# A change to a kernel

A Trainium2 kernel in raw Bass. Each change is traced through the code before it is run; then its result is given, and at the end why.

## The inputs

From the reference program:

~~~python
D_MODEL = 1024
BATCH = 1
SEQ = 256
DEPTH = 2
N_EVEN = (DEPTH + 1) // 2
N_ODD = DEPTH // 2
D_PLE = 256
D_FF = 2816
EPS = 1e-6
N_NORMS = 5
NEG_BIG = -1e30
F_MIN = 1e-6
LB_MAX = 0.999
A_HEADS = 8
A_HEAD_DIM = 64
A_WIDTH = A_HEADS * A_HEAD_DIM
A_CHUNK = 128
B_HEADS = 4
B_KEY_DIM = 128
B_VAL_DIM = 128
B_KW = B_HEADS * B_KEY_DIM
B_VW = B_HEADS * B_VAL_DIM
B_CHUNK = 64
EVEN_IN = 2 * A_WIDTH + 2 * B_KW + 2 * B_VW
EVEN_OUT = A_WIDTH + B_VW
C_HEADS = 8
C_NOPE = 128
C_ROPE = 64
C_V = 128
C_QK = C_NOPE + C_ROPE
Q_LORA = 384
KV_LORA = 256
ODD_IN = Q_LORA + KV_LORA + C_ROPE
ATTN_BLOCK = 128
ROPE_THETA = 10000.0
ATTN_SCALE = C_QK ** -0.5
DEPTH_2 = 1
ATTN_HEADS = 6
ATTN_HEAD_DIM = 64
ATTN_WIDTH = ATTN_HEADS * ATTN_HEAD_DIM
MOBA_BLOCK = 256
MOBA_TOPK = 3
MOBA_QUERY_CHUNK = 64
SSD_HEADS = 6
SSD_HEAD_DIM = 64
SSD_WIDTH = SSD_HEADS * SSD_HEAD_DIM
SSD_GROUPS = 2
SSD_STATE = 128
SSD_CONV = 4
SSD_CHUNK = 128
XBC_WIDTH = SSD_WIDTH + 2 * SSD_GROUPS * SSD_STATE
def setup_inputs(seed=0):
    out = dict(first_inputs(seed))
    for name, value in second_inputs(seed + 1).items():
        if name != "x":
            out[name + "_2"] = value
    return out
def setup_inputs(seed=0):
    import zlib
    import numpy as np
    out = dict(_drawn_inputs(seed))
    spreads = {}
    factors = {'gmlp_v_norm': 8.0,
     'gmlp_b_s': 8.0,
     'hgrn_out_norm': 8.0,
     'mla_q_a_norm': 8.0,
     'mla_kv_a_norm': 8.0,
     'mla_q_norm': 8.0,
     'mla_k_norm': 8.0,
     'conv_b_2': 7.12,
     'd_skip_2': 23.657,
     'ssd_norm_2': 15.111,
     'norm_ffn_2': 2.918,
     'norm_mix_2': 3.086,
     'dt_bias_2': 2.812,
     'a_log_2': 3.428,
     'pool_scale_2': 8.0}
    for name, (base, spread) in spreads.items():
        noise = np.random.default_rng([zlib.crc32(name.encode()), seed]).standard_normal(out[name].shape)
        drawn = base * np.exp(spread * noise) if base else spread * noise
        out[name] = __import__('jax').numpy.asarray(drawn.astype(out[name].dtype))
    for name, factor in factors.items():
        out[name] = (out[name] * factor).astype(out[name].dtype)
    return out
~~~

## The kernel

This version passes the check below. Parts that the changes do not touch are left out, as marked.

~~~python
import math
from contextlib import ExitStack
import concourse.bass as bass
from concourse import mybir
class Steps:
    def __init__(self, sem, names, calls=1):
        self.sem, self.names, self.calls, self.said = sem, names, calls, 0
    def after(self, name, call=0):
        return call * len(self.names) + self.names.index(name) + 1
    def done(self, instruction, name, call=0):
        self.said += 1
        assert self.said == self.after(name, call), (name, self.names[(self.said - 1) % len(self.names)])
        instruction.then_inc(self.sem, 1)
def build_block(nc, io, out):
    f32, f32r, i32 = mybir.dt.float32, mybir.dt.float32r, mybir.dt.int32
    ALU, ACT, AX = mybir.AluOpType, mybir.ActivationFunctionType, mybir.AxisListType
    P = 128
    T, D = io["x"].shape[1:]
    TT = T // P
    KT = D // P
# ... lines 21 to 28 left out
    PLAN = ["ffn", "even", "ffn", "ple", "ffn", "mla", "ffn", "ple", "hybrid", "ffn"]
# ... lines 30 to 48 left out
    with ExitStack() as stack:
# ... lines 50 to 59 left out
        hth = sb("hth", [P, KT, T], f32r)
        htl = sb("htl", [P, KT, T], f32r)
# ... lines 62 to 99 left out
        def bank(b, w=512):
            return ps[:, b, 0:w]
# ... lines 102 to 107 left out
        weights_used = sem("weights_used")
# ... lines 109 to 115 left out
        x_ready = sem("x_ready")
        half_ready = sem("half_ready")
# ... lines 118 to 122 left out
        cols_high = sem("cols_high")
# ... lines 124 to 171 left out
        def split_high(act, n):
            if n < 2:
                act.wait_ge(first_loaded[n], 32)
                nc.scalar.activation(first_part(wh, n, 0), first_part(raw, n, 0), ACT.Copy).then_inc(first_high, 1)
                act.wait_ge(raw_loaded[n], 32)
                nc.scalar.activation(first_part(wh, n, 1), first_part(raw, n, 1), ACT.Copy).then_inc(high_ready, 1)
# ... lines 178 to 206 left out
        def product(o, xh, xl, a, b, first, last):
            nc.tensor.matmul(o, xh, b, start=first, stop=False)
            nc.tensor.matmul(o, xh, a, start=False, stop=False)
            return nc.tensor.matmul(o, xl, a, start=False, stop=last)
        def by_rows(outs, k, n, kk, w, first, last, off=0, cols_n=None):
            c = cols_n or w
            a, b = wh[:, n % RING, kk * w + off:kk * w + off + c], wl[:, n % RING, kk * w + off:kk * w + off + c]
            for tt in range(TT):
                m = product(outs[tt], hth[:, k, tt * P:(tt + 1) * P], htl[:, k, tt * P:(tt + 1) * P], a, b, first, last)
            return m
        def by_columns(o, k, n, kk, w, off, first, last):
            c = kk * w + off
            a, b = high_of(n)[:, c:c + P], low_of(n)[:, c:c + P]
            nc.tensor.matmul(o, b, hth[:, k, :], start=first, stop=False)
            nc.tensor.matmul(o, a, hth[:, k, :], start=False, stop=False)
            return nc.tensor.matmul(o, a, htl[:, k, :], start=False, stop=last)
        def project_out(pe, s, c, n, by_halves=True, rest=None, order=(0, 1, 2, 3)):
            for j in range(4):
# ... lines 225 to 229 left out
                for i, (kk, half, tt) in enumerate(pieces):
                    k, at = 2 * order[j] + kk, kk * D + half * 512
                    m = product(bank(4 + 2 * tt + half), hth[:, k, tt * P:(tt + 1) * P], htl[:, k, tt * P:(tt + 1) * P],
                                wh[:, (n + j) % RING, at:at + 512], wl[:, (n + j) % RING, at:at + 512], j + kk == 0, j + kk == 4)
                    if j == 3 and i == 3:
                        m.then_inc(half_ready if by_halves else tile_ready, 1)
# ... lines 236 to 276 left out
        def turn_x(pe, s, b, to):
            if s == 0:
                pe.wait_ge(x_loaded, 16 * TT)
            else:
                pe.wait_ge(x_ready, 4 * (s - 1) + (3 + b // 2 if PLAN[s - 1] == "ple" else 2 * (b // 2 + 1)))
            turn_bank(b, KT, x, to)
        def turn_act(act, s, c, n_k, gain=None, banks=(0, 1, 2, 3), dst=None, part=None, order=(0, 1, 2, 3)):
            dst = hth if dst is None else dst
            for i in range(*(part or (0, (n_k + 1) // 2))):
                b = order[i]
                act.wait_ge(turned, bank_base[s][c] + i + 1)
                for k in range(2 * b, min(2 * b + 2, n_k)):
                    o = (k % 2) * T
                    g = 1.0 if gain is None else cols[:, gain + k:gain + k + 1]
                    m = nc.scalar.activation(dst[:, k, :], ps[:, banks[b], o:o + T], ACT.Copy, scale=g)
                m.then_inc(cols_high, 1)
        def turn_dve(dve, s, c, n_k, gain=None, banks=(0, 1, 2, 3), dst=None, dst_h=None, part=None, order=(0, 1, 2, 3)):
            dst = htl if dst is None else dst
            dst_h = hth if dst_h is None else dst_h
            for i in range(*(part or (0, (n_k + 1) // 2))):
                b = order[i]
                dve.wait_ge(cols_high, bank_base[s][c] + i + 1)
                for k in range(2 * b, min(2 * b + 2, n_k)):
                    o = (k % 2) * T
                    g = 1.0 if gain is None else cols[:, gain + k:gain + k + 1]
                    m = nc.vector.scalar_tensor_tensor(out=dst[:, k, :], in0=ps[:, banks[b], o:o + T], scalar=g,
                                                       in1=dst_h[:, k, :].bitcast(f32), op0=ALU.mult, op1=ALU.subtract)
                m.then_inc(cols_low, 1)
# ... lines 305 to 310 left out
        def turn_tile(pe, s, tt, u):
            pe.wait_ge(x_ready, 4 * (s - 1) + 2 * tt + u + 1)
# ... lines 313 to 315 left out
        def tile_act(act, s, tt, u, gain):
            act.wait_ge(turned, bank_base[s][0] + 2 * tt + u + 1)
            for k in range(4 * u, 4 * u + 4):
                m = nc.scalar.activation(hth[:, k, tt * P:(tt + 1) * P], tile_turned(tt, u, k), ACT.Copy,
                                         scale=cols[:, gain + k:gain + k + 1])
# ... lines 321 to 323 left out
        def tile_dve(dve, s, tt, u, gain):
            for k in range(4 * u, 4 * u + 4):
# ... lines 326 to 329 left out
                m = nc.vector.scalar_tensor_tensor(out=htl[:, k, tt * P:(tt + 1) * P], in0=tile_turned(tt, u, k),
                                                   scalar=cols[:, gain + k:gain + k + 1], in1=hth[:, k, tt * P:(tt + 1) * P].bitcast(f32),
# ... lines 332 to 342 left out
        def norm_act(act, s, gain, banks=(0, 1, 2, 3)):
            if s == 0:
                turn_act(act, s, 0, KT, gain, banks, part=(0, 1))
                act_ahead.through(act, 0)
                turn_act(act, s, 0, KT, gain, banks, part=(1, 3))
                act_ahead.through(act, 1)
                turn_act(act, s, 0, KT, gain, banks, part=(3, 4))
            elif gain is not None:
                turn_act(act, s, 0, KT, gain, banks, part=(0, 2))
                act_ahead.through(act, base[s] + 1)
                turn_act(act, s, 0, KT, gain, banks, part=(2, 4))
            if s == 0:
                act.wait_ge(x_loaded, 16 * TT)
            else:
                act.wait_ge(x_ready, 4 * s)
# ... lines 358 to 360 left out
        def norm_tiles_act(act, s, gain):
            for u in range(2):
                tile_act(act, s, 1, u, gain)
            nc.scalar.activation(xn[:, 1, :], x[:, 1, :], ACT.Square, scale=1 / math.sqrt(D),
                                 accum_out=mean_sq[:, 1:2]).then_inc(sq_ready, 1)
        def norm_pool(pool, s):
            for tt in range(TT):
                pool.wait_ge(sq_ready, TT * s + tt + 1)
# ... lines 369 to 374 stand in the diff
                dve_ahead.through(dve, 0)
                turn_dve(dve, s, 0, KT, gain, banks, part=(1, 3))
# ... lines 377 to 383 stand in the diff
            eng.wait_ge(rstd_ready, TT * (s + 1))
        def rms_diagonals(dve, s, r):
            rms(dve, s)
# ... lines 387 to 398 left out
        def add_result(dve, s, scale):
            following = base[s] + SLOTS_OF[PLAN[s]]
            dve_ahead.through(dve, following)
            for half in range(2):
                if half == 0:
                    dve.wait_ge(half_ready, len([p for p in PLAN[:s] if p != "ple"]) + 1)
                else:
                    dve.wait_ge(weights_used, base[s] + SLOTS_OF[PLAN[s]])
                for tt in range(TT):
# ... lines 408 to 413 stand in the diff
            d = w_down.rearrange("(k p) n -> p k n", p=P)
            def gate_up(slot, half, c0):
                v = raw_view(slot, 4, 2 * HC)
# ... lines 417 to 421 left out
            for j in range(2):
                if n == 0:
                    for i, (part, loaded) in enumerate(((slice(0, 2), first_loaded[j]), (slice(2, 4), raw_loaded[j]))):
                        for dst, src in gate_up(j, j, 0):
                            sp.dma_start(dst[:, part, :], src[:, part, :]).then_inc(loaded, 16)
# ... lines 427 to 439 left out
        def ffn_pe(pe, n, s, f):
            def gate_up(place, k, b=0):
                m = by_rows([bank(b), bank(b + 1)], k, place, k % 4, 2 * HC, k == 0, k == KT - 1)
                if k % 4 == 3:
                    m.then_inc(weights_used, 1)
            def down(place, first, last, halfway=None):
# ... lines 446 to 449 left out
                for i, (kk, tt, half) in enumerate(pieces):
                    at = kk * D + half * 512
                    m = product(bank(4 + 2 * tt + half), h[:, tt, kk * P:(kk + 1) * P], l[:, tt, kk * P:(kk + 1) * P],
# ... lines 453 to 456 left out
                    elif last and i == 3:
                        m.then_inc(half_ready, 1)
# ... lines 459 to 461 left out
            def turn_product(b=2):
                for tt in range(TT):
                    for kk in range(2):
                        at = tt * HC + kk * P
# ... lines 466 to 473 stand in the diff
                for b in range(4):
                    if s == 0 and b % 2 == 0:
                        for _ in range(8 if b == 0 else 0):
# ... lines 477 to 483 left out
                    if b == 0 and s > 0:
                        turn_x(pe, s, 2, FFN_BANKS[2])
                        turn_x(pe, s, 3, FFN_BANKS[3])
            def first_by_tiles(pe):
                for tt in range(TT):
                    for u in range(2):
                        take_slot(pe, n + u)
                        for kk in range(4):
                            k, at = 4 * u + kk, kk * 2 * HC
                            tile_by(pe, s, tt, k)
                            m = product(bank(tt), hth[:, k, tt * P:(tt + 1) * P], htl[:, k, tt * P:(tt + 1) * P],
                                        high_of(n + u)[:, at:at + 2 * HC], low_of(n + u)[:, at:at + 2 * HC], k == 0, k == KT - 1)
# ... lines 496 to 543 left out
        def ffn_act(act, n, s, f):
# ... lines 545 to 555 left out
            def high(c):
                act.wait_ge(blocks_moved, c * 16 + f * (NCH - 2) * 16)
                nc.scalar.activation(prod_tiles(prod_h), moved_tiles, ACT.Copy).then_inc(prod_high, 1)
            def high_turned(i, b, to):
                act.wait_ge(prod_turned, 2 * f + i)
                nc.scalar.activation(to[:, :, :], bank(b).rearrange("p (t k) -> p t k", t=TT), ACT.Copy)\
                  .then_inc(prod_high, 1)
            def split(c, j):
# ... lines 564 to 566 left out
                nc.scalar.activation(wh[:, r, :], raw[:, r, :], ACT.Copy).then_inc(high_ready, 1)
            if after_ple(s):
                norm_tiles_act(act, s, FFN_GAIN[f])
            else:
                norm_act(act, s, FFN_GAIN[f], FFN_BANKS)
# ... lines 572 to 598 left out
            if s + 1 in ple_of:
                turn_act(act, s + 1, 0, 2, dst=p_high, banks=(3,))
            act_ahead.before(act, n + FFN_SLOTS - 1)
        def ffn_dve(dve, n, s, f):
# ... lines 603 to 612 left out
            def low(c):
                dve.wait_ge(prod_high, c + (f * NCH + 1))
                nc.vector.tensor_tensor(prod_tiles(prod_l), moved_tiles, prod_tiles(prod_h).bitcast(f32),
                                        ALU.subtract).then_inc(prod_low, 1)
# ... lines 617 to 625 left out
            if after_ple(s):
                for u in range(2):
                    tile_dve(dve, s, 1, u, FFN_GAIN[f])
            else:
                norm_dve(dve, s, FFN_GAIN[f], FFN_BANKS)
# ... lines 631 to 656 left out
        FFN_BANKS = (2, 3, 4, 6)
# ... lines 658 to 660 left out
        FFN_GAIN = [GAINS, GAINS + 2 * KT, GAINS + 5 * KT, GAINS + 7 * KT, FFN2]
        fs = {s: PLAN[:s].count("ffn") for s in range(len(PLAN))}
# ... lines 663 to 742 left out
        def ple_act(act, s, l):
# ... lines 744 to 751 left out
            def part(tt, half):
# ... lines 753 to 760 left out
            def squares(tt, half):
                act.wait_ge(ple_vector.sem, ple_vector.after(f"product{tt}{half}", l))
# ... lines 763 to 791 left out
        def ple_dve(dve, s, l):
# ... lines 793 to 801 left out
            def gain(tt):
                for half in range(2):
                    o = slice(half * 512, (half + 1) * 512)
                    dve.wait_ge(ple_vector.sem, ple_vector.after(f"product{tt}{half}", l))
                    ple_vector.done(nc.vector.tensor_tensor(gained[:, tt, o], xn[:, tt, o], gain_row[:, o], ALU.mult), f"gained{tt}{half}", l)
            def add(tt):
                dve.wait_ge(ple_rstd.sem, ple_rstd.after(f"rstd{tt}", l))
                dve.wait_ge(ple_vector.sem, ple_vector.after(f"gained{tt}1", l))
                for half in range(2):
                    o = slice(half * 512, (half + 1) * 512)
                    nc.vector.scalar_tensor_tensor(out=x[:, tt, o], in0=gained[:, tt, o], scalar=ple_rs[:, tt:tt + 1],
                                                   in1=x[:, tt, o], op0=ALU.mult, op1=ALU.add).then_inc(x_ready, 1)
# ... lines 814 to 896 left out
        def even_pe(pe, s):
# ... lines 898 to 909 left out
            for b in range(4):
                turn_x(pe, s, b, b)
# ... lines 912 to 957 left out
            def under_g(k):
# ... lines 959 to 967 left out
                if k == 5:
# ... lines 969 to 971 left out
                    turn_bank(0, KT, xn, TURN_BANKS[0])
                    turn_bank(1, KT, xn, TURN_BANKS[1])
# ... lines 974 to 992 left out
            def out_piece(k, tt, half):
                r, at = (n + 12 + k // 2) % RING, (k % 2) * D + half * 512
                return product(bank(4 + 2 * tt + half), hth[:, k, tt * P:(tt + 1) * P], htl[:, k, tt * P:(tt + 1) * P],
                               wh[:, r, at:at + 512], wl[:, r, at:at + 512], k == 0, k == KT - 1)
# ... lines 997 to 1000 left out
            out_piece(0, 0, 0)
            turned_by(pe, s, 1, 2)
            out_piece(0, 0, 1)
            output(1)
            pe.wait_ge(EV_ACT.sem, EV_ACT.after("g"))
            for tt, k in ((1, 0), (0, 1), (1, 1)):
                for half in range(2):
                    m = out_piece(k, tt, half)
            m.then_inc(weights_used, 1)
            for j in range(1, 4):
                take_slot(pe, n + 12 + j)
                turned_by(pe, s, 1, j + 1)
                pieces = [(kk, half, tt) for kk in range(2) for half in range(2) for tt in range(TT)]
# ... lines 1014 to 1019 stand in the diff
                        turn_bank(2, KT, xn, TURN_BANKS[2])
                        turn_bank(3, KT, xn, TURN_BANKS[3])
                    if j == 3 and i == 3:
                        m.then_inc(half_ready, 1)
                m.then_inc(weights_used, 1)
        def even_act(act, s):
            n = base[s]
            act.wait_ge(x_ready, 4 * (s - 1))
            act.dma_start(e_w, io["gmlp_w_s"][0].rearrange("h t s -> t h s")).then_inc(w_loaded, 16)
            norm_act(act, s, GAINS + KT)
# ... lines 1030 to 1050 left out
            EV_ACT.done(scaled_rows(e_v, 4, ACT.Copy), "v")
# ... lines 1052 to 1055 left out
            EV_ACT.done(nc.scalar.activation(e_wt, ps[:, 2:4, :], ACT.Copy), "w_cols")
            act_ahead.through(act, n + 10)
            act.wait_ge(EV_PE.sem, EV_PE.after("keys_turned"))
            EV_ACT.done(nc.scalar.activation(e_keys, ps[:, 1:3, :], ACT.Copy), "keys")
# ... lines 1060 to 1063 left out
            turn_act(act, s, 1, KT, part=(0, 2), banks=TURN_BANKS)
# ... lines 1065 to 1067 left out
            for tt in range(TT):
                act.wait_ge(EV_PE.sem, EV_PE.after(f"o{tt}"))
                EV_ACT.done(nc.scalar.activation(e_o[:, tt, :], bank(2 + tt), ACT.Copy), f"o_copied{tt}")
# ... lines 1071 to 1074 left out
            turn_act(act, s, 1, KT, part=(2, 4), banks=TURN_BANKS)
# ... lines 1076 to 1096 left out
        def even_dve(dve, s):
            n = base[s]
            norm_dve(dve, s, GAINS + KT)
# ... lines 1100 to 1213 left out
        MH, NOPE, ROPE, QL, KVL = 8, 128, 64, 384, 256
# ... lines 1215 to 1220 left out
        m_k = ar(TT * MH * NOPE, "p (t h d) -> p t h d", t=TT, h=MH)
        m_krot = ar(TT * MH * ROPE, "p (t h d) -> p t h d", t=TT, h=MH)
        m_v = ar(TT * MH * NOPE, "p (t h d) -> p t h d", t=TT, h=MH)
        m_qt = ar(MH * T, "p (h t) -> p h t", h=MH)
        m_kt = ar(MH * T, "p (h t) -> p h t", h=MH)
        m_qrt = ar(MH // 2 * T, "p (h t) -> p h t", h=MH // 2)
        m_krt = ar(MH // 2 * T, "p (h t) -> p h t", h=MH // 2)
# ... lines 1228 to 1234 left out
        m_ss = ar(2 * TT * MH, "p (a t h) -> p a t h", a=2, t=TT)
        m_rs = ar(2 * TT * MH, "p (a t h) -> p a t h", a=2, t=TT)
# ... lines 1237 to 1245 left out
        m_ksq = xn[:, :, :].rearrange("p t (h d) -> p t h d", h=MH)
        ML_PE = Steps(sem("mla_pe"), ["k_turned0", "k_rope_turned0", "q_turned0", "scores0", "scores1", "q_turned1", "k_turned1",
# ... lines 1248 to 1250 left out
                      + [v for h in range(3, MH) for v in [f"turned{h}", f"rows_turned{h - 1}"] + [f"scores{h + 2}"] * (h + 2 < MH)
                         + [f"output{h}"]] + [f"rows_turned{MH - 1}"])
        ML_ACT = Steps(sem("mla_act"), ["sin", "c0", "c_sq_q", "c1", "c_sq_kv", "q0", "q_sq0", "k0", "k_sq0", "v0", "v1", "q1", "k_sq1",
                                        "q_sq1", "k_cols0", "q_cols0", "q2", "q_sq2", "q_cols1", "probs0", "q3", "probs1", "columns0",
                                        "k_cols1", "q_cols2", "q_cols3", "columns1", "row_high0", "probs2", "q_sq3"]
                       + [v for h in range(2, MH) for v in [f"columns{h}", f"row_high{h - 1}"] + [f"probs{h + 1}"] * (h + 1 < MH)]
                       + [f"row_high{MH - 1}"])
        ML_DVE = Steps(sem("mla_dve"), ["angles", "k_rotated", "q_rope0", "q_squares0", "k_squares0", "k_scaled0", "k_rope0", "k1",
# ... lines 1259 to 1262 left out
                       + [v for h in range(3, MH) for v in [f"row_low{h - 1}"] + [f"max{h + 2}"] * (h + 2 < MH) + [f"rows{h}"]]
                       + [f"row_low{MH - 1}"])
# ... lines 1265 to 1284 left out
        def mla_pe(pe, s):
# ... lines 1286 to 1290 left out
            for b in range(4):
                turn_x(pe, s, b, b)
            rows_product(pe, n, [bank(4), bank(5)], first_of=s)
            take_slot(pe, n + 2)
            for k in range(KT):
                m = by_rows([bank(6, 192), bank(7, 192)], k, n + 2, k, 192, k == 0, k == KT - 1)
# ... lines 1297 to 1324 left out
            def turn_k(g, banks, rope_bank):
                after_dve(f"k_scaled{g}")
                for h in range(4 * g, 4 * g + 4):
                    for tt in range(TT):
                        at = (h % 2) * T + tt * P
                        m = nc.tensor.transpose(ps[:, banks[h % 4 // 2], at:at + P], m_k[:, tt, h, :], ident[:, :])
# ... lines 1331 to 1376 left out
                m = nc.tensor.matmul(ps[:, 1, P:2 * P], m_probs_t[:, 2 * P:3 * P], m_v[:, 1, h, :], start=False, stop=True)
                ML_PE.done(m, f"output{h}")
            def turn_rows(h):
                after_dve(f"rows{h}")
# ... lines 1381 to 1399 stand in the diff
            after_act("q1")
            q_product(2, n + 7)
            after_act("q_cols0")
# ... lines 1403 to 1422 left out
            for h in range(2, MH):
# ... lines 1424 to 1427 left out
                else:
                    turn_rows(h - 1)
                    if h + 2 < MH:
                        scores(h + 2)
                out_product(h - 2, 0)
# ... lines 1433 to 1441 stand in the diff
                act.wait_ge(ML_PE.sem, ML_PE.after(name))
            norm_act(act, s, GAINS + (5 + 1) * KT)
            rms(act, s)
# ... lines 1445 to 1448 left out
            ML_ACT.done(scaled_rows(m_c[:, :, 0:512], 4, ACT.Copy), "c0")
            turn_act(act, s, 1, 5, QA, banks=(0, 1, 6), part=(0, 2))
# ... lines 1451 to 1459 left out
            scaled_rows(m_c[:, :, 512:640], 6, ACT.Copy, 128)
            for tt in range(TT):
                m = nc.scalar.activation(m_kr[:, tt, :], ps[:, 6 + tt, 128:192], ACT.Copy, scale=rstd[:, tt:tt + 1])
# ... lines 1463 to 1466 left out
            turn_act(act, s, 1, 5, QA, banks=(0, 1, 6), part=(2, 3))
            def q_rows(c):
                act.wait_ge(weights_used, n + 4 if c == 0 else n + 6 + c)
                for tt in range(TT):
                    m = nc.scalar.activation(m_q[:, tt, 2 * c:2 * c + 2, :], ps[:, Q_BANKS[c] + tt, 0:384].rearrange("p (h d) -> p h d", h=2),
                                             ACT.Copy, scale=m_crs[:, tt:tt + 1])
# ... lines 1473 to 1487 left out
            for tt in range(TT):
                m = nc.scalar.activation(m_k[:, tt, 0:4, :], kv(0)[:, tt, :, 0:NOPE], ACT.Copy, scale=m_crs[:, TT + tt:TT + tt + 1])
# ... lines 1490 to 1492 left out
            for tt in range(TT):
                m = nc.scalar.activation(m_v[:, tt, 0:4, :], kv(0)[:, tt, :, NOPE:2 * NOPE], ACT.Copy, scale=m_crs[:, TT + tt:TT + tt + 1])
# ... lines 1495 to 1497 left out
            for dst, part in ((m_k, slice(0, NOPE)), (m_v, slice(NOPE, 2 * NOPE))):
                m = nc.scalar.activation(dst[:, 0, 4:8, :], kv(4)[:, 0, :, part], ACT.Copy, scale=m_crs[:, TT:TT + 1])
# ... lines 1500 to 1506 left out
            def k_cols(g, b0, b1):
                after_pe(f"k_turned{g}")
                for j, b in enumerate((b0, b1)):
                    m = nc.scalar.activation(m_kt[:, 4 * g + 2 * j:4 * g + 2 * j + 2, :].rearrange("p h t -> p (h t)"), bank(b), ACT.Copy,
                                             scale=cols[:, KN:KN + 1])
                ML_ACT.done(m, f"k_cols{g}")
            def q_cols(c, b):
                after_pe(f"q_turned{min(c, 2)}")
                ML_ACT.done(nc.scalar.activation(m_qt[:, 2 * c:2 * c + 2, :].rearrange("p h t -> p (h t)"), bank(b), ACT.Copy,
# ... lines 1516 to 1522 left out
            def columns(h):
# ... lines 1524 to 1526 left out
                ML_ACT.done(nc.scalar.activation(m_probs_t, bank(0, 3 * P), ACT.Copy), f"columns{h}")
            def row_high(h):
                after_pe(f"rows_turned{h}")
                ML_ACT.done(nc.scalar.activation(hth[:, h, :], ps[:, 1, T:2 * T], ACT.Copy), f"row_high{h}")
# ... lines 1531 to 1548 left out
            for h in range(2, MH):
                columns(h)
                row_high(h - 1)
                if h + 1 < MH:
# ... lines 1553 to 1556 left out
            row_high(MH - 1)
# ... lines 1558 to 1580 left out
        def mla_dve(dve, s):
# ... lines 1582 to 1586 left out
            norm_dve(dve, s, GAINS + (5 + 1) * KT)
# ... lines 1588 to 1597 left out
            rest, part = 2 * math.pi, 6.28125
            for _ in range(3):
                dve_link(dve, nc.vector.scalar_tensor_tensor(out=m_ang, in0=m_n, scalar=-part, in1=m_ang, op0=ALU.mult, op1=ALU.add))
                rest -= part
                part = math.ldexp(round(math.ldexp(rest, 20)), -20) if _ == 0 else rest
# ... lines 1603 to 1718 left out
            for h in range(3, MH):
                row_low(h - 1)
                if h + 2 < MH:
# ... lines 1722 to 1726 left out
            row_low(MH - 1)
# ... lines 1728 to 1773 left out
        HA_ACT = Steps(sem("hyb_attn_act"), ["probs0", "columns0", "probs1", "columns1", "probs2", "columns2", "row_high0", "probs3",
                                             "columns3", "probs4", "columns4", "row_high1", "probs5", "columns5", "ssd_high",
                                             "rest_high"])
        HA_DVE = Steps(sem("hyb_attn_dve"), ["max0", "max1", "max2", "rows0", "max3", "rows1", "y_squares", "max4", "row_low0", "rows2",
                                             "max5", "rows3", "row_low1", "rows4", "y_rows", "rows5", "ssd_low", "rest_low"])
# ... lines 1779 to 1789 left out
        def hybrid_pe(pe, s):
            n = base[s]
            for b in range(4):
                turn_x(pe, s, b, b)
# ... lines 1794 to 1846 left out
            def turn_qk(ks, banks, name):
                for i, k in enumerate(ks):
                    for tt in range(TT):
                        at = (i % 2) * T + tt * P
                        m = nc.tensor.transpose(ps[:, banks[i // 2], at:at + P], h_u[:, tt, k * P:(k + 1) * P], ident[:, :])
# ... lines 1852 to 1874 left out
            turn_qk((4, 5), (2,), "k_turned")
            pe.wait_ge(HY_DVE.sem, HY_DVE.after("pool_low"))
            for g in range(SG):
                c = slice(g * SR * SD, (g + 1) * SR * SD)
# ... lines 1879 to 1887 stand in the diff
            def attn_scores(h):
                for qt in range(TT):
                    c0, w = qt * P, (qt + 1) * P
                    m = nc.tensor.matmul(ps[:, h % 2, c0:c0 + w], hyb_q(h, 0)[:, qt * P:(qt + 1) * P], hyb_q(h, 1)[:, 0:w],
                                         start=True, stop=True)
                HA_PE.done(m, f"scores{h}")
            def attn_turn(h):
                pe.wait_ge(HA_ACT.sem, HA_ACT.after(f"probs{h}"))
# ... lines 1896 to 1898 left out
            def attn_output(h):
                pe.wait_ge(HA_ACT.sem, HA_ACT.after(f"columns{h}"))
                if h in (2, 4):
                    pe.wait_ge(HA_DVE.sem, HA_DVE.after(f"row_low{h // 2 - 1}"))
                elif h > 0:
                    pe.wait_ge(HA_DVE.sem, HA_DVE.after(f"rows{h - 1}"))
# ... lines 1905 to 1911 left out
            def attn_rows(j):
                pe.wait_ge(HA_DVE.sem, HA_DVE.after(f"rows{2 * j + 1}"))
# ... lines 1914 to 1918 left out
            out_piece(6, 0)
# ... lines 1920 to 1923 left out
            out_piece(6, 1)
            attn_turn(0)
            attn_scores(2)
            out_piece(7, 0)
# ... lines 1928 to 1934 left out
            out_piece(7, 1).then_inc(weights_used, 1)
# ... lines 1936 to 1939 left out
            out_piece(0, 0)
# ... lines 1941 to 1943 left out
            out_piece(0, 1)
            attn_output(4)
            attn_turn(5)
            out_piece(1, 0)
            attn_output(5)
            pe.wait_ge(HA_DVE.sem, HA_DVE.after("y_rows"))
            HA_PE.done(turn_rows((4, 5), 0), "ssd_turned")
            out_piece(1, 1).then_inc(weights_used, 1)
            pe.wait_ge(HA_DVE.sem, HA_DVE.after("rows5"))
            HA_PE.done(turn_rows((2, 3), 1), "rest_turned")
            pe.wait_ge(HA_DVE.sem, HA_DVE.after("ssd_low"))
            take_slot(pe, n + 14)
            for k in (4, 5):
                for half in range(2):
                    m = out_piece(k, half)
# ... lines 1959 to 1970 stand in the diff
            HY_ACT.done(nc.scalar.activation(h_ea, a_log[:, :], ACT.Exp), "ea")
            rms(act, s)
            act_ahead.before(act, n + 5)
            act.wait_ge(weights_used, n + 6)
            for tt in range(TT):
                m = nc.scalar.activation(h_prow[:, tt, :], ps[:, 4 + tt, SH:SH + HC], ACT.Copy, scale=rstd[:, tt:tt + 1])
# ... lines 1977 to 1984 left out
            HY_ACT.done(scaled_rows(h_u[:, :, 1024:1536], 0, ACT.Copy), "u2")
# ... lines 1986 to 1988 left out
            nc.scalar.activation(h_xs, ps[:, 2:4, 0:3 * P], ACT.Copy)
            HY_ACT.done(nc.scalar.activation(h_b, ps[:, 2:4, 3 * P:4 * P], ACT.Copy), "xs_rows")
# ... lines 1991 to 1994 left out
            HY_ACT.done(scaled_rows(h_u[:, :, 0:512], 4, ACT.Copy), "u0")
# ... lines 1996 to 2001 left out
            HY_ACT.done(nc.scalar.activation(h_qkt[:, 0:4, :], ps[:, 0:2, :], ACT.Copy), "qk_cols")
            act.wait_ge(weights_used, n + 12)
            HY_ACT.done(scaled_rows(h_u[:, :, 512:1024], 6, ACT.Copy), "u1")
            act.wait_ge(HY_PE.sem, HY_PE.after("pool_turned"))
            HY_ACT.done(nc.scalar.activation(hth[:, 6:8, :].rearrange("p k t -> p (k t)"), bank(3), ACT.Copy), "pool_high")
            act.wait_ge(HY_PE.sem, HY_PE.after("k_turned"))
            HY_ACT.done(nc.scalar.activation(h_qkt[:, 4:6, :].rearrange("p k t -> p (k t)"), bank(2), ACT.Copy), "k_cols")
            act_ahead.through(act, n + 14)
            def probs(h):
                act.wait_ge(HA_DVE.sem, HA_DVE.after(f"max{h}"))
# ... lines 2012 to 2014 left out
                HA_ACT.done(m, f"probs{h}")
            def columns(h):
                act.wait_ge(HA_PE.sem, HA_PE.after(f"turned{h}"))
                HA_ACT.done(nc.scalar.activation(h_probs_t[h % 2], bank(2, 3 * P), ACT.Copy), f"columns{h}")
            def row_high(j):
                act.wait_ge(HA_PE.sem, HA_PE.after(f"rows_turned{j}"))
                HA_ACT.done(nc.scalar.activation(hth[:, j, :], ps[:, 3, T:2 * T], ACT.Copy), f"row_high{j}")
            probs(0)
            for h in range(GH):
                columns(h)
                if h in (2, 4):
                    row_high(h // 2 - 1)
                if h + 1 < GH:
                    probs(h + 1)
                if h == 3:
                    act_ahead.through(act, n + 15)
            act.wait_ge(HA_PE.sem, HA_PE.after("ssd_turned"))
            HA_ACT.done(nc.scalar.activation(hth[:, 4:6, :].rearrange("p k t -> p (k t)"), bank(0), ACT.Copy), "ssd_high")
            act.wait_ge(HA_PE.sem, HA_PE.after("rest_turned"))
            HA_ACT.done(nc.scalar.activation(hth[:, 2:4, :].rearrange("p k t -> p (k t)"), bank(1), ACT.Copy), "rest_high")
            act_ahead.before(act, n + 15)
        def hybrid_pool(pool, s):
            pool_link(pool, nc.gpsimd.memset(h_pw, 0.0))
            for b in range(2):
                pool.dma_start(h_pw[64 * b:64 * b + 64, :, 64 * b:64 * b + 64],
                               io["pool_w_2"][0].rearrange("(a b) c d -> b c a d", b=2)[b]).then_inc(pw_loaded, 16)
# ... lines 2041 to 2058 left out
            pool.wait_ge(HA_DVE.sem, HA_DVE.after("y_squares"))
            pool_link(pool, nc.gpsimd.tensor_scalar(h_yss, h_yss, 1.0 / (SR * SD), EPS, ALU.mult, ALU.add))
            HY_POOL.done(nc.gpsimd.tensor_tensor(h_yrs, h_yss, minus_half[:, 0:4], ALU.pow), "y_rstd")
        def hybrid_dve(dve, s):
# ... lines 2063 to 2161 left out
            def low(k, n_k, src):
                return nc.vector.tensor_tensor(htl[:, k:k + n_k, :].rearrange("p k t -> p (k t)"), src,
                                               hth[:, k:k + n_k, :].bitcast(f32).rearrange("p k t -> p (k t)"), ALU.subtract)
            dve.wait_ge(HY_ACT.sem, HY_ACT.after("pool_high"))
            HY_DVE.done(low(6, 2, bank(3)), "pool_low")
# ... lines 2167 to 2173 left out
            def maxima(h):
# ... lines 2175 to 2183 left out
                HA_DVE.done(nc.vector.tensor_reduce(sm[:, 1:2], pr[:, P:3 * P], AX.X, ALU.max, negate=True), f"max{h}")
            def rows(h):
# ... lines 2186 to 2191 left out
                HA_DVE.done(m, f"rows{h}")
            def row_low(j):
                dve.wait_ge(HA_ACT.sem, HA_ACT.after(f"row_high{j}"))
                HA_DVE.done(low(j, 1, ps[:, 3, T:2 * T]), f"row_low{j}")
# ... lines 2196 to 2206 left out
            HA_DVE.done(nc.vector.tensor_reduce(h_yss, h_ysq.rearrange("p t n -> p (t n)").rearrange("p (n d) -> p n d", d=SR * SD),
# ... lines 2208 to 2218 left out
            HA_DVE.done(nc.vector.tensor_tensor(xn[:, :, 384:768].rearrange("p t (g d) -> p t g d", g=SG),
                                                h_y.rearrange("p t (g d) -> p t g d", g=SG),
                                                repeated(h_yrs.rearrange("p (t g) -> p t g", t=TT), 3, SR * SD), ALU.mult), "y_rows")
            rows(5)
            dve_ahead.through(dve, n + 15)
            dve.wait_ge(HA_ACT.sem, HA_ACT.after("ssd_high"))
            HA_DVE.done(low(4, 2, bank(0)), "ssd_low")
            dve.wait_ge(HA_ACT.sem, HA_ACT.after("rest_high"))
            HA_DVE.done(low(2, 2, bank(1)), "rest_low")
            add_result(dve, s, 1.0)
        def skip(y, xs):
            for tt in range(TT):
                m = nc.vector.tensor_tensor(y[:, tt * SH:(tt + 1) * SH, :], xs[:, tt * SH:(tt + 1) * SH, :],
                                            repeated(d_skip[:, :], 2, SD), ALU.mult)
            return m
# ... lines 2234 to 2257 left out
        def final_dve(dve):
# ... lines 2259 to 2270 left out
            dve.wait_ge(gain_loaded, 16 * (PLAN.count("ple") + 1))
# ... lines 2272 to 2291 left out
        def _(sp):
            for tt in range(TT):
                sp.dma_start(x[:, tt, :], io["x"][0, tt * P:(tt + 1) * P, :]).then_inc(x_loaded, 16)
            for s, name in enumerate(PLAN):
                n, f = base[s], fs[s]
# ... lines 2297 to 2302 left out
                if name == "ple":
                    ple_load(sp, s, ples[s])
                if name == "ffn":
# ... lines 2306 to 2316 left out
        def _(pool):
# ... lines 2318 to 2325 left out
            for s, name in enumerate(PLAN):
# ... lines 2327 to 2335 left out
                if name == "ple":
# ... lines 2337 to 2339 left out
        def _(act):
            load_rows(act, PARAM_ROWS)
            act.wait_ge(cols_turned, 1)
            nc.scalar.activation(cols[:, :], ps[:, 3, 0:ROWS_A], ACT.Copy).then_inc(cols_ready, 1)
            nc.scalar.activation(conv_cols[:, :], ps[:, 3, P:P + ROWS_B], ACT.Copy).then_inc(cols_ready, 1)
# ... lines 2345 to 2347 left out
            for s, name in enumerate(PLAN):
# ... lines 2349 to 2351 left out
                    mla_act(act, s)
                if name == "hybrid":
                    hybrid_act(act, s)
                if name == "ple":
# ... lines 2356 to 2362 stand in the diff
            final_act(act)
        @block.vector
        def _(dve):
            dve.wait_ge(cols_ready, 2)
# ... lines 2367 to 2374 left out
            for s, name in enumerate(PLAN):
# ... lines 2376 to 2383 left out
                if name == "ple":
                    ple_dve(dve, s, ples[s])
                if name == "ffn":
                    ffn_dve(dve, base[s], s, fs[s])
            final_dve(dve)
        @block.tensor
        def _(pe):
# ... lines 2391 to 2397 left out
            for s, name in enumerate(PLAN):
# ... lines 2399 to 2404 left out
                if name == "ple":
                    ple_pe(pe, s, ples[s])
                if name == "ffn":
                    ffn_pe(pe, base[s], s, fs[s])
# ... lines 2409 to 2427 left out
~~~

## The check

Each version is built for the chip and then run in the instruction-level simulator with its race detector on. The run must end, and the outputs must be finite and agree with the reference within bounds. A version can fail by a data race, a semaphore race, a deadlock, NaN or inf, wrong values, a read of memory that it has not written, or a refusal by the build. The simulator fills memory that was never written with NaN and refuses most reads of bytes that still belong to an earlier tile. The race detector takes semaphore waits and drains, with what follows from them, as order. Queue order serves between TensorE's matmuls and transposes, except in the row-tile case below; on another engine it does not order a compute instruction's write after an earlier compute instruction's read, whatever the distance. It also counts as data races, when nothing orders them, two engines on one PSUM bank and 32-partition quadrant, reads included; two matmuls from different row tiles of one tiling mode into one bank and quadrant; and two Pool instructions in which different Q7 cores both read or both write the same 16 partitions, the cores being counted from each operand's start partition. A wait on an engine's compute instruction covers its earlier compute instructions. Most reads of SBUF or PSUM bytes last written under another tensor's name are refused, padding included.

## Change 1, to the kernel above

~~~diff
--- before.py
+++ after.py
@@ -369,6 +369,12 @@
                 pool_link(pool, nc.gpsimd.tensor_scalar(mean_sq[:, tt:tt + 1], mean_sq[:, tt:tt + 1], EPS, None, ALU.add))
                 nc.gpsimd.tensor_tensor(rstd[:, tt:tt + 1], mean_sq[:, tt:tt + 1], minus_half[:, 0:1], ALU.pow)\
                   .then_inc(rstd_ready, 1)
+        def turned_ahead(s):
+            return 0 < s < len(PLAN) and PLAN[s] == "ffn" and PLAN[s - 1] != "ple"
+        def turn_ahead(pe, s):
+            if turned_ahead(s):
+                for b in range(2):
+                    turn_x(pe, s, b, FFN_BANKS[b])
         def norm_dve(dve, s, gain, banks=(0, 1, 2, 3)):
             if s == 0:
                 turn_dve(dve, s, 0, KT, gain, banks, part=(0, 1))
@@ -377,7 +383,8 @@
                 dve_ahead.through(dve, 1)
                 turn_dve(dve, s, 0, KT, gain, banks, part=(3, 4))
             else:
-                turn_dve(dve, s, 0, KT, gain, banks, part=(0, 2))
+                if not turned_ahead(s):
+                    turn_dve(dve, s, 0, KT, gain, banks, part=(0, 2))
                 dve_ahead.through(dve, base[s] + 1)
                 turn_dve(dve, s, 0, KT, gain, banks, part=(2, 4))
         def rms(eng, s):
@@ -408,6 +415,8 @@
                     a = x[:, tt, half * 512:(half + 1) * 512]
                     nc.vector.scalar_tensor_tensor(out=a, in0=bank(4 + 2 * tt + half), scalar=scale, in1=a,
                                                    op0=ALU.mult, op1=ALU.add).then_inc(x_ready, 1)
+                if half == 0 and turned_ahead(s + 1):
+                    turn_dve(dve, s + 1, 0, KT, FFN_GAIN[fs[s + 1]], FFN_BANKS, part=(0, 2))
         def ffn_load(sp, n, w_gate, w_up, w_down):
             g = w_gate.rearrange("(k p) n -> p k n", p=P)
             u = w_up.rearrange("(k p) n -> p k n", p=P)
@@ -466,8 +475,9 @@
                         m = nc.tensor.transpose(ps[:, b, at:at + P], prod[:, tt, kk * P:(kk + 1) * P], ident[:, :])
                 m.then_inc(prod_turned, 1)
             def first_by_features(pe):
-                turn_x(pe, s, 0, FFN_BANKS[0])
-                turn_x(pe, s, 1, FFN_BANKS[1])
+                if not turned_ahead(s):
+                    turn_x(pe, s, 0, FFN_BANKS[0])
+                    turn_x(pe, s, 1, FFN_BANKS[1])
                 if s == 0:
                     turn_x(pe, s, 2, FFN_BANKS[2])
                     turn_x(pe, s, 3, FFN_BANKS[3])
@@ -1014,6 +1024,8 @@
                 if j == 3:
                     pieces.sort(key=lambda v: v[1])
                 for i, (kk, half, tt) in enumerate(pieces):
+                    if j == 3 and i == 7:
+                        turn_ahead(pe, s + 1)
                     m = out_piece(2 * j + kk, tt, half)
                     if j == 1 and i == 3:
                         pe.wait_ge(rows_ready, TT * (call_base[s][1] + 1))
@@ -1381,19 +1393,19 @@
                 for tt in range(TT):
                     m = nc.tensor.transpose(ps[:, 1, T + tt * P:T + (tt + 1) * P], xn[:, tt, h * P:(h + 1) * P], ident[:, :])
                 ML_PE.done(m, f"rows_turned{h}")
-            def out_product(h, half):
+            def out_product(h, half, tts=range(TT)):
                 place = n + 9 + h // 2
                 if half == 0:
                     after_dve(f"row_low{h}")
                     if h % 2 == 0:
                         take_slot(pe, place)
                 at = (h % 2) * D + half * 512
-                for tt in range(TT):
+                for tt in tts:
                     m = product(bank(4 + 2 * tt + half), hth[:, h, tt * P:(tt + 1) * P], htl[:, h, tt * P:(tt + 1) * P],
                                 wh[:, place % RING, at:at + 512], wl[:, place % RING, at:at + 512], h == 0, h == MH - 1)
                 if h == MH - 1 and half == 0:
                     m.then_inc(half_ready, 1)
-                if h % 2 == 1 and half == 1:
+                if h % 2 == 1 and half == 1 and tts[-1] == TT - 1:
                     m.then_inc(weights_used, 1)
             turn_k(0, (2, 3), 4)
             turn_q(0, (5,), 6)
@@ -1433,9 +1445,13 @@
                 output(h)
                 out_product(h - 2, 1)
             turn_rows(MH - 1)
-            for h in (MH - 2, MH - 1):
-                out_product(h, 0)
-                out_product(h, 1)
+            out_product(MH - 2, 0)
+            out_product(MH - 2, 1, (0,))
+            out_product(MH - 1, 0)
+            out_product(MH - 2, 1, (1,))
+            out_product(MH - 1, 1, (0,))
+            turn_ahead(pe, s + 1)
+            out_product(MH - 1, 1, (1,))
         def mla_act(act, s):
             n = base[s]
             def after_pe(name):
@@ -1879,9 +1895,9 @@
                 m = nc.tensor.matmul(ps[:, 3, c], h_c[:, 5 + g, P:T], h_state[:, c], start=True, stop=True)
             HY_PE.done(m, "y")
             OUT_PLACE = {k: n + 12 + OUT_ORDER.index(k // 2) for k in range(KT)}
-            def out_piece(k, half):
+            def out_piece(k, half, tts=range(TT)):
                 at, r = (k % 2) * D + half * 512, OUT_PLACE[k] % RING
-                for tt in range(TT):
+                for tt in tts:
                     m = product(bank(4 + 2 * tt + half), hth[:, k, tt * P:(tt + 1) * P], htl[:, k, tt * P:(tt + 1) * P],
                                 wh[:, r, at:at + 512], wl[:, r, at:at + 512], k == 6, k == 3)
                 return m
@@ -1959,12 +1975,12 @@
             m.then_inc(weights_used, 1)
             pe.wait_ge(HA_DVE.sem, HA_DVE.after("rest_low"))
             take_slot(pe, n + 15)
-            for half in range(2):
-                for k in (2, 3):
-                    m = out_piece(k, half)
-                if half == 0:
-                    m.then_inc(half_ready, 1)
-            m.then_inc(weights_used, 1)
+            out_piece(2, 0)
+            out_piece(3, 0).then_inc(half_ready, 1)
+            out_piece(2, 1)
+            out_piece(3, 1, (0,))
+            turn_ahead(pe, s + 1)
+            out_piece(3, 1, (1,)).then_inc(weights_used, 1)
         def hybrid_act(act, s):
             n = base[s]
             norm_act(act, s, MIX2)
@@ -2356,7 +2372,7 @@
                     ple_act(act, s, ples[s])
                 if name == "ffn":
                     if s == len(PLAN) - 1:
-                        act.wait_ge(x_ready, 4 * s)
+                        act.wait_ge(x_ready, 4 * (s - 1) + 2)
                         act.dma_start(gain_row[:, :], io["norm_final_2"].rearrange("(o n) -> o n", o=1).partition_broadcast(P))\
                            .then_inc(gain_loaded, 16)
                     ffn_act(act, base[s], s, fs[s])
~~~

### Trace

1. The hunks, in order:
 - New `turned_ahead`/`turn_ahead`: `turn_x` for b=0,1 of the next block, into `FFN_BANKS[0:2]` = banks 2 and 3; semaphores x_ready and turned.
 - `norm_dve`: skips `turn_dve` part (0,2) for blocks turned ahead.
 - `add_result`: after the half 0 adds, runs that `turn_dve` for s+1 (reads banks 2,3 and hth, writes htl[:, 0:4], increments cols_low).
 - `first_by_features`: drops its first two `turn_x` calls for such blocks.
 - Even: `turn_ahead` before piece i=7 of j=3.
 - MLA `out_product`: gains `tts`; the weights_used increment is tied to the last tt.
 - MLA tail: reordered, `turn_ahead` before the last product.
 - Hybrid `out_piece`: gains `tts`.
 - Hybrid tail: rewritten, `turn_ahead` before `out_piece(3, 1, (1,))`.
 - ACT, last block: x_ready wait goes from 4*s=36 to 4*8+2=34 before the gain_row DMA.

2. Which blocks are affected? PLAN is ffn, even, ffn, ple, ffn, mla, ffn, ple, hybrid, ffn. `turned_ahead` is true for s=2, 6 and 9. At s=4 and s=8 it is false (previous block ple, and hybrid, respectively), and s+1=10 is excluded. Each true case follows even, mla or hybrid, and each of those three got its `turn_ahead` call. The counts on turned stay equal.

3. Does the PE wait for something that cannot come? For s=9, `turn_x` with b=0,1 waits x_ready 4*8 + 2*(0+1) = 34. That is the two half 0 adds of the hybrid, whose own wait is half_ready. In the hybrid tail `out_piece(3, 0).then_inc(half_ready, 1)` precedes `turn_ahead`. In even, i==3 precedes i==7. In MLA, `out_product(MH - 1, 0)` increments it before. The printed waits are reachable. b=0,1 cover k=0..3, columns 0..511, which is exactly half 0.

4. Does DVE hang between the halves? It waits cols_high bank_base+1 and +2, which ACT gives from `turn_act(... part=(0, 2))`, the first action of the s>0 path of `norm_act`. With the old wait at 36, ACT would have needed the half 1 adds that DVE had not reached. The new 34 removes that cycle. Half 1 of the adds then waits weights_used, raised by the last PE piece, which waits on nothing later. The ends of `even_act` and `mla_act`, and ffn_act lines 545 to 555, are left out; no printed line makes a cycle.

5. The gain_row DMA at 34: the printed reader is `ple_dve`'s `gain`, in block 7, ahead of the adds that bring x_ready to 32 on the same engine. A wait for 34 covers it.

6. Banks 2 and 3 at the transposes. In the hybrid, among other places, ACT reads them in `columns` and `row_high`, and DVE in `row_low`. The x_ready=34 adds come after rest_low on DVE, which waits ACT's "rest_high", later on ACT than all those reads. In MLA the same chain runs through row_high7 and row_low7. In even, the PE has passed `turned_by(pe, s, 1, 4)` before j=3, and the x_ready wait adds the DVE side. The output sums sit in banks 4 to 7, so the transposes do not touch their written bits.

7. MLA arithmetic: the order is (6, half 0), (6,1,tt0), (7, half 0), (6,1,tt1), (7,1,tt0), turn, (7,1,tt1). Banks 5 and 7 each get h=6 before h=7, stop on h=7. weights_used rises only at (7,1,(1,)), because `tts[-1]` is 0 for `(0,)`. One increment, as before.

8. Now the operands of the piece left after the turn. Once turned rises, ACT may overwrite hth: for i=0, b=0, it writes hth[:, 0] and hth[:, 1]; for i=1, b=1, it writes `dst[:, k, :]` for k=2 and 3. DVE follows with htl[:, 0..3]. What does the late piece still read?
 - Even: i=7 of j=3 has kk=1, so k=7, tt=1. It reads hth[:, 7], outside 0..3. All earlier pieces precede the transposes on the PE, and matmuls complete in program order, so the turned wait covers them.
 - MLA: h=7, again hth[:, 7]. Disjoint.
 - Hybrid: `out_piece(3, 1, (1,))` has k=3. It reads hth[:, 3, 128:256] and htl[:, 3, 128:256].

9. Is anything between that read and ACT's write of hth[:, 3, :]? The hybrid's K order ends with 2,3 (`k == 3` is the stop flag), and the default turn order (0,1,2,3) puts k=2,3 in b=1. On the PE: transposes for b=1 increment turned, then the three matmuls of k=3, half 1, tt 1 are issued. On ACT: `act.wait_ge(turned, bank_base[s][c] + i + 1)` with i=1, then activation into hth[:, 2] and hth[:, 3]. That turned value is given before the last matmuls, so it does not cover them. The event that would cover them is weights_used, incremented by that very piece; `norm_act` reaches `turn_act` part (0,2) before `act_ahead.through(act, base[s] + 1)`. ACT's earlier printed wait is x_ready 34, also before the piece. `act_ahead.before(act, n + 15)` concerns splitting slots; its body is left out, and it is likely not tied to the use of the last one.

10. DVE side: `turn_dve` waits cols_high, derived from the same turned, then writes htl[:, 3, :], while the third matmul `nc.tensor.matmul(o, xl, a, ...)` reads htl[:, 3, 128:256]. DVE's weights_used wait stands in half 1, after this `turn_dve`. So a second unordered pair lies there. Before the change, both transposes came after the whole of k=3, and turned covered it.

11. Weighing: even and MLA leave k=7 for the tail and stay clean. The hybrid leaves k=3, one of the four tiles the early turn overwrites. The program can run to its end, with a PE read of hth[:, 3] and an ACT write of it unordered, and likewise htl[:, 3] with DVE. Damaged values might follow on some timings, but the unordered access is present on every schedule. A data race is the forecast.

Verdict before the run: it fails with a data race (chance of passing: 4 in 100).

### Result

The version failed with a data race.

~~~text
RaceCondition: Single-core race (core 0)
WRITE(hth) without proper synchronization with prior op READ(hth) which is PE instruction #5417, but this WRITE is only synchronized with PE instructions through #5415.
Prior Instruction I-7112 :  PE Matmult out=[dt.float32@ps_set+3584:[[4096, 128], [1, 512]]] in=[dt.float32r@wh_set+1536:[[6144, 128], [1, 512]], dt.float32r@hth_set+896:[[2048, 128], [1, 128]]] start_tensor_calc=False stop_tensor_calc=False tile_size=(128, 128) tile_position=(0, 0) 
Current Instruction I-1842 : ACT Activation out=[dt.float32r@hth_set+768:[[2048, 128], [1, 256]]] in=[dt.float32@ps_set+1792:[[4096, 128], [1, 256]], 0, dt.float32@cols_set+91:[[115, 128], [1, 1]], 0] func=ActivationFunctionType.Copy  update:S[cols_high]++1
~~~

## Trying a fix

Step 9 found this: PE #5417 is the k=3, tt=1 product reading `hth+896` into bank 7; I-1842 is ACT's k=3 write at `hth+768`, covered only through #5415. The b=1 transposes must follow `out_piece(3, 1, (1,))`; b=0 may stay early, since its columns are 0 and 1.

~~~diff
--- before.py
+++ after.py
@@ -372,7 +372,7 @@
         def turned_ahead(s):
             return 0 < s < len(PLAN) and PLAN[s] == "ffn" and PLAN[s - 1] != "ple"
-        def turn_ahead(pe, s):
+        def turn_ahead(pe, s, bs=(0, 1)):
             if turned_ahead(s):
-                for b in range(2):
+                for b in bs:
                     turn_x(pe, s, b, FFN_BANKS[b])
         def norm_dve(dve, s, gain, banks=(0, 1, 2, 3)):
@@ -1980,6 +1980,7 @@
             out_piece(2, 1)
             out_piece(3, 1, (0,))
-            turn_ahead(pe, s + 1)
+            turn_ahead(pe, s + 1, (0,))
             out_piece(3, 1, (1,)).then_inc(weights_used, 1)
+            turn_ahead(pe, s + 1, (1,))
         def hybrid_act(act, s):
             n = base[s]
~~~

The second `turned` increment now follows every read of k=3, so it orders ACT's write of `hth` and, through `cols_high`, DVE's write of `htl`. The first releases only columns 0 and 1. Counts and their order on each semaphore stay the same, and the last product waits for nothing new. Even and MLA keep k=7 late. The remaining risk is a later fault in block 9 or in left-out lines that the first race hid. Chance of passing: 88 in 100.

The patched version passed the check.

The run confirms that the reported race is gone and that splitting the early turn makes no deadlock; the patched version was not run on a chip. It is a cure: the `turned` increment for columns 2 and 3 now follows their last read. It gives up having the b=1 transposes ahead of the hybrid's last piece. "The b=1 transposes must follow `out_piece(3, 1, (1,))`" is too strong: what must follow that piece is the overwriting of column 3, which it reads. The transposes could stay ahead of it if ACT waited for the piece's `weights_used` increment before it wrote that column of `hth`; DVE's write of `htl` would follow through `cols_high`. That version was not run. No other printed place needs mending.

## Why change 1 failed

The deciding rule comes from the message and the code: a wait on PE covers only what precedes the increment. In the passing kernel both calls of `turn_x` stood in `first_by_features`, after the whole hybrid product, so `turned` covered the read. The skill's architecture overview calls unsynchronised concurrent access a real hazard, so a chip is exposed too. Whether its timing would corrupt values was not run.

The trace in hindsight. Steps 8 and 9 decided it, and both hold. The result settles the doubt over `act_ahead.before(act, n + 15)`, whose body is left out: it gives ACT no order after the late piece.

Step 10's second pair, the DVE write of `htl[:, 3, :]` against the piece's third matmul, is not named by the message, so it rests on the code alone. The patched version orders it too, since `cols_high` for b=1 then follows from a `turned` increment that comes after the piece.

The deadlock check in step 4 and the even bank check in step 6 lean partly on left-out lines. The patched version keeps the even and MLA parts and the wait for 34, and passes in the simulator.

To carry over. When the next block's transposes move ahead of a product's last piece, list the tiles which that piece still reads and compare them with the tiles overwritten on the transposes' semaphore. Do this for each caller, since the order of k may differ.
